# A change to a kernel

A Trainium2 kernel in raw Bass. Each change is traced through the code before it is run; then its result is given, and at the end why.

## The inputs

From the reference program:

~~~python
D_MODEL = 1024
BATCH = 1
SEQ = 2048
DEPTH = 2
GRID_W = 64
CTX_LEN = 256
N_MIXERS = 2
N_A = (DEPTH + 1) // 2
N_B = DEPTH // 2
N_HEADS = 8
NOPE_DIM = 128
ROPE_DIM = 64
V_DIM = 128
Q_LORA = 384
KV_LORA = 256
ATTN_W = N_HEADS * V_DIM
MLA_IN = Q_LORA + KV_LORA + ROPE_DIM + ATTN_W
ROPE_BASE = 10000.0
Q_BLOCK = 128
CONV_W = D_MODEL
CONV_K = 31
CONV_PAD = CONV_K // 2
EPS = 1e-6
kernel_name = "hybrid_mla_conformer_prefix_dit"
_drawn_inputs = setup_inputs
def setup_inputs(seed: int = 0) -> dict:
    key = jax.random.key(seed)
    ks = iter(jax.random.split(key, 32))
    f32 = jnp.float32
    def nrm(shape, scale):
        return jax.random.normal(next(ks), shape, f32) * scale
    d = D_MODEL
    return {
        "x": nrm((BATCH, SEQ, d), 1.0),
        "c": nrm((BATCH, d), 1.0),
        "ctx": nrm((BATCH, CTX_LEN, d), 1.0),
        "c_ctx": nrm((d,), 1.0),
        "w_mod": nrm((DEPTH, d, 3 * d), 0.3 * d ** -0.5),
        "b_mod": nrm((DEPTH, 3 * d), 0.01),
        "g_pre": 1.0 + nrm((DEPTH, d), 0.02),
        "g_post": 1.0 + nrm((DEPTH, d), 0.02),
        "mla_w_in": nrm((N_A, d, MLA_IN), d ** -0.5),
        "mla_g_q": 1.0 + nrm((N_A, Q_LORA), 0.02),
        "mla_w_uq": nrm((N_A, Q_LORA, N_HEADS * (NOPE_DIM + ROPE_DIM)), Q_LORA ** -0.5),
        "mla_g_kv": 1.0 + nrm((N_A, KV_LORA), 0.02),
        "mla_w_ukv": nrm((N_A, KV_LORA, N_HEADS * (NOPE_DIM + V_DIM)), KV_LORA ** -0.5),
        "mla_w_o": nrm((N_A, ATTN_W, d), ATTN_W ** -0.5),
        "cv_w_in": nrm((N_B, d, 3 * CONV_W), d ** -0.5),
        "cv_w_dw": nrm((N_B, CONV_K, 1, CONV_W), CONV_K ** -0.5),
        "cv_b_dw": nrm((N_B, CONV_W), 0.01),
        "cv_g_ln": 1.0 + nrm((N_B, CONV_W), 0.02),
        "cv_b_ln": nrm((N_B, CONV_W), 0.01),
        "cv_w_o": nrm((N_B, CONV_W, d), CONV_W ** -0.5),
    }
def setup_inputs(seed=0):
    import zlib
    import numpy as np
    out = dict(_drawn_inputs(seed))
    spreads = {}
    factors = {'ctx': 5.01,
     'c_ctx': 3.106,
     'b_mod': 3.262,
     'g_pre': 8.0,
     'g_post': 8.0,
     'mla_g_q': 8.0,
     'mla_g_kv': 8.0,
     'cv_b_dw': 46.778,
     'cv_g_ln': 35.909,
     'cv_b_ln': 64.0}
    for name, (base, spread) in spreads.items():
        noise = np.random.default_rng([zlib.crc32(name.encode()), seed]).standard_normal(out[name].shape)
        drawn = base * np.exp(spread * noise) if base else spread * noise
        out[name] = __import__('jax').numpy.asarray(drawn.astype(out[name].dtype))
    for name, factor in factors.items():
        out[name] = (out[name] * factor).astype(out[name].dtype)
    return out
~~~

## The kernel

This version passes the check below. Parts that the changes do not touch are left out, as marked.

~~~python
import itertools
from contextlib import ExitStack
import numpy as np
import concourse.bass as bass
from concourse import mybir
F32 = mybir.dt.float32
F32R = mybir.dt.float32r
ALU = mybir.AluOpType
ACT = mybir.ActivationFunctionType
AXX = mybir.AxisListType.X
P = 128
D = 1024
KD = D // P
SEQ, CTX = 2048, 256
TOK = SEQ + CTX
BLK = 512
NBLK = SEQ // BLK
HEADS, NOPE, ROPE, VDIM = 8, 128, 64, 128
QL, KVL = 384, 256
KQ, KKV = QL // P, KVL // P
CONV_K, PAD = 31, 15
PHASES = 8
CCH = P // PHASES
NCOL = SEQ // PHASES
# ... lines 25 to 29 left out
NCHUNK = 5
# ... lines 31 to 35 left out
class Chain:
    def __init__(self, eng, sem, base=0):
        self.eng, self.sem, self.base, self.n = eng, sem, base, 0
    def __call__(self, ins):
        self.n += 1
        ins.then_inc(self.sem, 1)
        self.eng.wait_ge(self.sem, self.base + self.n)
class Net:
    def __init__(self, nc, stack):
        self.nc, self.stack = nc, stack
    def sem(self, name):
        return self.nc.alloc_semaphore(name=name)
    def sems(self, name, n):
# ... lines 49 to 54 stand in the diff
TURN_AT = ((2, 8, 9), (4, 9, 10), (6, 7, 9))
# ... lines 56 to 64 left out
def placed(nc, name, shape, dtype, at):
    with ExitStack() as st:
        if at:
            st.enter_context(nc.sbuf_tensor("to_" + name, [P, at // 4], F32))
        return st.enter_context(nc.sbuf_tensor(name, shape, dtype))
def load_first(nc, net, sp, pieces):
    for x in pieces:
        if x < 2 * NCHUNK:
            dst, src, sem = ((net.kr_raw, net.kr, net.s_krin), (net.k_raw, net.kn[0], net.s_k1))[x // NCHUNK]
# ... lines 74 to 79 left out
def first_high(nc, net, act, step):
    if step == 0:
        act.wait_ge(net.s_krin, 16 * NCHUNK)
        nc.scalar.activation(net.krhi[:], net.kr_raw[:], ACT.Copy).then_inc(net.s_krhi, 1)
    if step == 1:
        act.wait_ge(net.s_k1, 16 * NCHUNK)
        for c in range(NCHUNK):
            nc.scalar.activation(net.khi[:, chunk(c)], net.k_raw[:, chunk(c)], ACT.Copy).then_inc(net.s_khi, 1)
    if step == 2:
        act.wait_ge(net.s_q[0], 48)
        nc.scalar.activation(net.qhi[:, 0], net.qst[:, 0], ACT.Copy).then_inc(net.s_qhi, 1)
        nc.scalar.activation(net.qr_hl[:, 0], net.qrst[:, 0], ACT.Copy).then_inc(net.s_qhi, 1)
def first_low(nc, net, dve, step):
    if step == 0:
        dve.wait_ge(net.s_krhi, 1)
        nc.vector.tensor_tensor(net.krlo[:], net.kr_raw[:], net.krhi[:].bitcast(F32), ALU.subtract).then_inc(net.s_kr, 1)
    if step == 1:
        for c in range(NCHUNK):
            dve.wait_ge(net.s_khi, c + 1)
            nc.vector.tensor_tensor(net.klo[:, chunk(c)], net.k_raw[:, chunk(c)], net.khi[:, chunk(c)].bitcast(F32),
                                    ALU.subtract).then_inc(net.s_klo, 1)
    if step == 2:
        dve.wait_ge(net.s_qhi, 2)
        nc.vector.tensor_tensor(net.qlo[:, 0], net.qst[:, 0], net.qhi[:, 0].bitcast(F32), ALU.subtract)
        nc.vector.tensor_tensor(net.qr_hl[ROPE:P, 0], net.qrst[ROPE:P, 0], net.qr_hl[ROPE:P, 0].bitcast(F32),
                                ALU.subtract).then_inc(net.s_qlo, 1)
# ... lines 106 to 111 left out
def heads_low(nc, net, dve, p):
    dve.wait_ge(net.s_ohi, p + 1)
    nc.vector.tensor_tensor(net.o_lo[:, p % 2], net.o_raw[:, p % 2], net.o_hi[:, p % 2].bitcast(F32),
                            ALU.subtract).then_inc(net.s_olo, 1)
def w_o0_high(nc, net, act, k):
    act.wait_ge(net.s_w0[k], 16)
    nc.scalar.activation(net.w0hi[:, k], net.w0raw[:, k], ACT.Copy).then_inc(net.s_w0hi, 1)
def w_o0_low(nc, net, dve, k):
# ... lines 120 to 125 stand in the diff
    nc.tensor.matmul(out, whi, xhi, start=first, stop=False)
    nc.tensor.matmul(out, whi, xlo, start=False, stop=False)
    return nc.tensor.matmul(out, wlo, xhi, start=False, stop=last)
# ... lines 129 to 153 left out
def front(nc, net):
# ... lines 155 to 163 left out
        kind, i = name[0], int(name[1])
# ... lines 165 to 167 left out
        if kind in "RG":
# ... lines 169 to 190 left out
    with nc.cleanup_on_exit(), ExitStack() as st:
# ... lines 192 to 195 left out
        whi, wlo = sb("whi", [P, 3, D], F32R), sb("wlo", [P, 3, D], F32R)
# ... lines 197 to 205 left out
        raw = lat[:, 0:6 * BLK].rearrange("p (m n) -> p m n", m=6)
        xn = lat[:, 6 * BLK:11 * BLK].rearrange("p (m n) -> p m n", m=5)
# ... lines 208 to 219 left out
        msum = sb("msum", [P, MOD_FIRST, 2])
# ... lines 221 to 227 stand in the diff
        s_st, s_rst = net.s_st, net.sems("fr_rstored", 2)
        s_c, s_again = net.sems("fr_c_in", 2), net.sems("fr_mod_again", 2)
        (s_small, s_gains, s_csilu, s_mdot, s_mod, s_amul, s_add, s_whi, s_wlo, s_ss, s_rt, s_rx, s_slice, s_h,
         s_hhi, s_hlo, s_out, s_eva, s_evd, s_sq, s_ssum, s_sum, s_root, s_rinv, s_xn, s_xhi, s_xlo, s_cs, s_rob,
         s_rope, s_kr, s_krot, s_const, s_xr, s_rxst, s_rxin, s_xsq, s_xadd, s_xroot, s_xinv) = (net.sem("fr_" + n) for n in (
# ... lines 233 to 236 left out
        mod, amul, cc = net.mod, net.amul, net.cc
        block = st.enter_context(nc.Block())
# ... lines 239 to 493 left out
            def w_high(g):
                n = width_of(seq[g][1])
                act.wait_ge(s_w[g % 3], 16 * (g // 3 + 1))
                if 3 <= g < KD + 2:
                    act.wait_ge(s_slice, g - 2)
                elif g >= 3:
                    act.wait_ge(s_out, first_out[g - 2])
                nc.scalar.activation(whi[:, g % 3, 0:n], w_slot(g)[:, 0:n], ACT.Copy).then_inc(s_whi, 1)
# ... lines 502 to 662 left out
            def w_low(g):
                n = width_of(seq[g][1])
                dve.wait_ge(s_whi, g + 1)
                nc.vector.tensor_tensor(wlo[:, g % 3, 0:n], w_slot(g)[:, 0:n], whi[:, g % 3, 0:n].bitcast(F32),
                                        ALU.subtract).then_inc(s_wlo, 1)
# ... lines 668 to 811 left out
def attention(nc, net):
# ... lines 813 to 819 left out
    WO = 256
    TB = WO // P
    NT = SEQ // P
    RB = BLK // P
    WO_HIGH, WO_LOW, POOL_LOW = 7, 2, 2
    with nc.cleanup_on_exit(), ExitStack() as st:
        to = lambda n, s, at: placed(nc, "ao_" + n, s, F32, at)
        whi, wlo, ohi, olo = net.w0hi, net.w0lo, net.o_hi, net.o_lo
        hb, x1b = to("hb", [P, 4, BLK], 49152), to("ob", [P, 2, D], 57344)
        gpd, ytmp = to("gp", [P, D], 65536), to("tmp", [P, D], 69632)
        xt, junk = to("x", [P, 4, D], 73728), to("junk", [P, D], 124928)
        ss, rr, sx, rx = (to(n, [P, NT], 90112 + 4 * NT * i) for i, n in enumerate(("ss", "rr", "sx", "rx")))
        xn = to("xn", [P, 2 * RB, D], 161792)
        hlast = net.h1raw[:, HOMES[NBLK - 1]]
# ... lines 834 to 850 left out
        og = sb("og", [P, 2, BLK])
# ... lines 852 to 858 stand in the diff
        MCOL = TOK - (NCHUNK - 1) * BLK
# ... lines 860 to 862 left out
        s_g = net.sems("at_g_in", 2)
        s_ogst = net.s_ogst
        s_wmod = net.sems("at_wmod_in", 2)
# ... lines 866 to 876 left out
        s_x, s_st, s_hst = net.sems("ao_x_in", 4), net.sems("ao_stored", 2), net.sems("ao_h_stored", 4)
        s_wlo, s_olo, s_wlo_first, s_olo_first = net.s_w0lo, net.s_olo, net.sem("w_o0_low_first"), net.sem("og_low_first")
        (s_gpd, s_y, s_ss, s_rt, s_rs, s_tmp, s_x1, s_sx, s_rtx, s_rx, s_xn, s_To, s_hid,
# ... lines 880 to 885 stand in the diff
        def index(h, j):
            return h * NBH + j
# ... lines 888 to 891 left out
        def tail(i):
# ... lines 893 to 900 stand in the diff
            return (t, range(2 * i, 2 * i + 2)) if 0 <= t < LB and i < KD // 2 else (t, range(0))
        def width(t):
            return BLK if t < LB else BLK - P
# ... lines 904 to 942 left out
        def _(sp):
# ... lines 944 to 1008 left out
            for n in range(NT):
                if n % TB == 0 and n and n // TB + 1 < NT // TB:
                    p = n // TB + 1
                    sp.wait_ge(s_y, n)
# ... lines 1013 to 1021 stand in the diff
                        store_h(t, k)
                sp.wait_ge(s_x1, n + 1)
                sp.dma_start(net.x1[n * P:(n + 1) * P, :], x1b[:, n % 2]).then_inc(s_st[n % 2], 16)
                if n + 4 < NT:
# ... lines 1026 to 1031 left out
        def _(pe):
# ... lines 1033 to 1124 left out
            def turn(t, k):
# ... lines 1126 to 1131 left out
                for r in range(width(t) // P):
                    mm = nc.tensor.transpose(To[:, n % 2, r * P:(r + 1) * P],
                                             xn[:, t % 2 * RB + r, k * P:(k + 1) * P], net.ident[:])
                mm.then_inc(s_To, 1)
# ... lines 1136 to 1142 stand in the diff
                        c = slice(h * BLK, (h + 1) * BLK)
                        for k in range(KD):
                            pe.wait_ge(net.s_w0hi, k + 1)
                            nc.tensor.matmul(yo[:, n, c], ohi[:, p, k, tok], whi[:, k, c], start=k == 0, stop=False)
                            nc.tensor.matmul(yo[:, n, c], olo[:, p, k, tok], whi[:, k, c], start=False, stop=False)
                for h in range(2):
                    c = slice(h * BLK, (h + 1) * BLK)
                    for k in range(KD):
                        if n == 0:
                            pe.wait_ge(s_wlo_first if k < POOL_LOW else s_wlo, k + 1 if k < POOL_LOW else k + 1 - POOL_LOW)
# ... lines 1153 to 1173 stand in the diff
                act.wait_ge(s_k, h * 16)
                if not (isinstance(h, int) and h == 0):
                    act.wait_ge(s_qk, h * (NBH * QT * NCHUNK) - (NCHUNK - 1 - c))
                nc.scalar.activation(khi[:, chunk(c)], kst[:, chunk(c)], ACT.Copy).then_inc(s_khi, 1)
# ... lines 1178 to 1270 left out
            def stat(n):
# ... lines 1272 to 1278 stand in the diff
                act.wait_ge(s_x1, n + 1)
                act.wait_ge(s_ss, n + 1)
                nc.scalar.activation(junk[:], x1b[:, n % 2], ACT.Square, accum_out=sx[:, n:n + 1]).then_inc(s_sx, 1)
                act.wait_ge(s_sx, n + 1)
                root_mean(nc, net, rx[:, n:n + 1], sx[:, n:n + 1], D).then_inc(s_rtx, 1)
            def modulated(t, k):
                n = t * KD + k
                act.wait_ge(s_To, n + 1)
                if n >= 4 and t < LB:
                    act.wait_ge(s_hst[n % 4], 16 * (n // 4))
                w = width(t)
# ... lines 1290 to 1314 stand in the diff
            def k_low(h, c):
                dve.wait_ge(s_khi, h * NCHUNK + (c + 1))
                nc.vector.tensor_tensor(klo[:, chunk(c)], kst[:, chunk(c)], khi[:, chunk(c)].bitcast(F32),
                                        ALU.subtract).then_inc(s_klo, 1)
# ... lines 1319 to 1433 left out
            def residual(n):
# ... lines 1435 to 1441 stand in the diff
                if n >= 2:
                    dve.wait_ge(s_st[n % 2], 16 * (n // 2))
                nc.vector.tensor_tensor(x1b[:, n % 2], ytmp[:], xt[:, n % 4], ALU.add).then_inc(s_x1, 1)
            def normalise(n):
                dve.wait_ge(s_rtx, n + 1)
                nc.vector.reciprocal(rx[:, n:n + 1], rx[:, n:n + 1]).then_inc(s_rx, 1)
                dve.wait_ge(s_rx, n + 1)
# ... lines 1449 to 1454 stand in the diff
            dve.wait_ge(s_gpd, 16)
# ... lines 1456 to 1466 stand in the diff
            def gate(h, j):
# ... lines 1468 to 1504 left out
def convolution(nc, net, hhi, hlo, z0, zs, qs):
    GROUPS = D // P
# ... lines 1507 to 1509 left out
    W = NCOL
    TB = W // P
    NB = SEQ // W
    HK = KD // 2
    PARTS = P // PHASES
    EACH = D // PARTS
    with nc.cleanup_on_exit(), ExitStack() as st:
# ... lines 1517 to 1526 left out
        warm, ss, rr, gln, bln = (at_byte(n, [P, w], CW_HOME + 11776 + 32 * i) for i, (n, w) in enumerate((
            ("warm", 2), ("ss", 2), ("rr", 2), ("gln", KD), ("bln", KD))))
        xt, ob = at_byte("x", [P, 2, D], 32768), at_byte("ob", [P, 2, D], 53248)
        gp, tmp, junk = (at_byte(n, [P, D], 40960 + 4096 * i) for i, n in enumerate(("gp", "tmp", "junk")))
# ... lines 1531 to 1535 left out
        whi, wlo = sb("whi", [P, 3, D], F32R), sb("wlo", [P, 3, D], F32R)
        sig = sb("sig", [P, 2, BLK])
        ub = sb("ub", [P, 2, PHASES, BLK // PHASES])
        raw = sb("raw", [P, 4, NCOL])
        HALO = OFFS // 2
        uhi, ulo = (sb(n, [P, 2, NCOL + 2 * HALO], F32R) for n in ("uhi", "ulo"))
# ... lines 1542 to 1547 left out
        bdw = sb("bdw", [P, GROUPS * CH])
# ... lines 1549 to 1555 stand in the diff
        s_ubst, s_zst = net.sems("ci_product_stored", 2), net.sems("ci_z_stored", 2)
        s_band = net.sems("ci_band_in", 3)
        s_raw, s_zr, s_acc = net.sems("ci_raw_in", 4), net.sems("ci_z_in", 2), net.sems("ci_acc_stored", 2)
        (s_const, s_pad, s_whi, s_wlo, s_ab, s_g, s_sig, s_mul, s_uhi, s_ulo, s_bhi, s_blo, s_cv,
         s_z, s_zero, s_z0, s_d, s_zs, s_dsq, s_qs, s_ut, s_tap, s_turn, s_gate) = (net.sem("ci_" + n) for n in (
             "const", "pad", "whi", "wlo", "ab", "g", "sig", "mul", "uhi", "ulo", "bhi", "blo",
             "cv", "z", "zero", "z0", "d", "zs", "dsq", "qs", "ut_in", "tap", "turned", "gate"))
        s_h = net.sems("ci_h_in", 2 * (NBLK - 1))
        s_hhi, s_hlo = net.sem("ci_hhi"), net.sem("ci_hlo")
# ... lines 1565 to 1567 left out
        (s_oconst, s_owhi, s_owlo, s_same, s_m, s_all, s_dev, s_m2, s_stat, s_mu, s_rt, s_rs, s_zc, s_zn, s_v, s_vg,
         s_vhi, s_vlo, s_y, s_ss, s_mr, s_rr, s_tmp, s_out) = (net.sem("co_" + n) for n in (
# ... lines 1570 to 1572 left out
        NH = NBLK * KD
        CONST = 48
# ... lines 1575 to 1588 stand in the diff
            return B if (g, s) == (GROUPS - 1, G) else s
        L = GROUPS - 1
        TAIL = ((G, L - 1, 2), (G, L, 0), (C, L, 0), (C, L, 1), (G, L, 1), (C, L, 2), (C, L, 3), (C, L, 4), (G, L - 1, 3),
# ... lines 1592 to 1634 left out
        at = {x: n for n, x in enumerate(sums)}
# ... lines 1636 to 1661 left out
        def columns(dram, g, b):
# ... lines 1663 to 1674 stand in the diff
                _, g, b = x
                m, t = place[x], block_of(b, g)
# ... lines 1677 to 1720 left out
            def load_w1(k):
                if k == 0:
                    sp.wait_ge(s_g, gate_no[G, L, 1] + 1)
                sp.dma_start(net.w1raw[:, k], net.w_o1[:, k]).then_inc(net.s_wo1[k], 16)
            def load_zg(b, k, which):
                dst, src, sem = ((z, net.z_phases, s_zin), (gt, net.gate1, s_gtin))[which]
                sp.dma_start(dst[b % 2][:, k], src[k, :, b].rearrange("g p n -> p g n")).then_inc(
# ... lines 1728 to 1734 stand in the diff
                    sp.wait_ge(s_tap, N_TAP)
                    for k in range(2):
                        sp.wait_ge(s_zst[k], 16 * (nth(L - 1, CH - 1) + 1) // 2)
# ... lines 1738 to 1744 left out
            for x in order:
                kind, g, b = x
                if kind == C:
# ... lines 1748 to 1754 left out
                    if g == L:
                        first_loads(b)
# ... lines 1757 to 1763 stand in the diff
                done = (L if x == TAIL[0] else g) if x == TAIL[0] or x == (G, g, 0) and g < L else None
# ... lines 1765 to 1816 left out
        def _(act):
            def w_high(g, s):
                act.wait_ge(s_w[s], g * 16 + 16)
                if (g, s) == (L, G):
                    act.wait_ge(s_ab, GROUPS * 2 * NBLK)
                elif g:
                    if s == G:
                        act.wait_ge(s_g, g * NBLK)
                    else:
                        act.wait_ge(s_ab, g * 2 * NBLK)
                nc.scalar.activation(whi[:, slot(g, s)], wst[:, s], ACT.Copy).then_inc(s_whi, 1)
            def h_high(n):
                if n >= KD:
                    act.wait_ge(s_h[(n - KD) // 4], 16)
                nc.scalar.activation(h_tile(hhi, n), h_tile(raw_h, n), ACT.Copy).then_inc(s_hhi, 1)
# ... lines 1832 to 1837 left out
            def gate(x):
# ... lines 1839 to 1841 left out
                nc.scalar.activation(ub[:, m % 2].rearrange("p s n -> p n s"),
                                     ps[:, number[x] % 6].rearrange("p (n s) -> p n s", s=PHASES),
# ... lines 1844 to 1849 stand in the diff
                nc.scalar.activation(uhi[:, q % 2, HALO:HALO + NCOL], raw[:, q % 4], ACT.Copy).then_inc(s_uhi, 1)
                act.wait_ge(s_band[n % 3], 16 * (n // 3 + 1))
                nc.scalar.activation(bhi[:, q % 2], band[:, n % 3], ACT.Copy).then_inc(s_bhi, 1)
# ... lines 1853 to 1899 left out
            def stat(b, u):
# ... lines 1901 to 1904 left out
                if n >= 2:
                    act.wait_ge(s_tmp, n - 1)
                nc.scalar.activation(junk[:], yp[:, u], ACT.Square, accum_out=ss[:, u:u + 1]).then_inc(s_ss, 1)
                act.wait_ge(s_ss, n + 1)
                root_mean(nc, net, rr[:, u:u + 1], ss[:, u:u + 1], D).then_inc(s_mr, 1)
            def weights_high(first, last):
# ... lines 1911 to 1924 stand in the diff
                    for y in parts_at(x):
# ... lines 1926 to 1929 left out
                for y in weights_at(x):
# ... lines 1931 to 1948 stand in the diff
                    square_before(TAPPED[i], q)
# ... lines 1950 to 1984 left out
            stat(NB - 1, 1)
# ... lines 1986 to 1992 stand in the diff
                m, n, src = place[x], pair(x), ps[:, number[x] % 6]
                dve.wait_ge(s_ab, 2 * n + 2)
# ... lines 1995 to 2005 left out
            def tap(n):
                i, t = n // CONV_K, n % CONV_K
                g = TAPPED[i]
                u = ut[:, t:t + SEQ]
                if t == 0:
                    dve.wait_ge(s_ut, 16 * (i + 1))
                    if i:
                        dve.wait_ge(s_turn, PHASES * i)
                    nc.vector.tensor_scalar(acc[:], u, tw[:, g, 0:1], tb[:, g:g + 1], ALU.mult, ALU.add).then_inc(s_tap, 1)
                else:
# ... lines 2016 to 2054 left out
            def h_low(n):
                dve.wait_ge(s_hhi, n + 1)
                nc.vector.tensor_tensor(h_tile(hlo, n), h_tile(raw_h, n), h_tile(hhi, n).bitcast(F32),
                                        ALU.subtract).then_inc(s_hlo, 1)
# ... lines 2059 to 2112 left out
            def first_part(step, i):
# ... lines 2114 to 2132 left out
                if step == "low":
# ... lines 2134 to 2149 stand in the diff
            dve.wait_ge(s_zero, 1)
            for x in order:
# ... lines 2152 to 2157 left out
                for y in weights_at(x):
# ... lines 2159 to 2170 stand in the diff
                    nc.vector.tensor_copy(pick[:], phase[:].unsqueeze(2).to_broadcast([P, PHASES, P])).then_inc(s_same, 1)
                if x == (G, L - 1, 3):
# ... lines 2173 to 2235 left out
        @block.tensor
        def _(pe):
# ... lines 2238 to 2256 stand in the diff
                        pe.wait_ge(s_same, 2)
                        nc.tensor.matmul(pall[:, 0:W], same[:].rearrange("p c s -> p (c s)"), mean[:], start=True,
                                         stop=True).then_inc(s_all, 1)
                mm.then_inc(s_g if kind == G else s_ab, 1)
            def convolve(g, q):
# ... lines 2262 to 2266 left out
                for j in range(OFFS):
                    c = slice(j * P, (j + 1) * P)
                    mm = split3(nc, ps[:, 6 + q % 2, 0:NCOL], bhi[:, q % 2, c], blo[:, n % 3, c], uhi[:, q % 2, j:j + NCOL],
# ... lines 2270 to 2309 left out
            for b in range(1, NB):
                for u in range(TB):
# ... lines 2312 to 2315 left out
                    for h in range(2):
                        c = slice(h * BLK, (h + 1) * BLK)
                        for k in range(KD):
# ... lines 2319 to 2322 left out
                            mm = split3(nc, yp[:, u, c], vhi[b % 2][:, k, tok], vlo[b % 2][:, k, tok],
# ... lines 2324 to 2327 left out
def build(nc, io, out):
    with ExitStack() as stack:
        net = Net(nc, stack)
        sb = lambda n, s, d=F32: stack.enter_context(nc.sbuf_tensor(n, s, d))
        scratch = lambda n, s: nc.dram_tensor(n, s, F32, kind="Internal").ap()
        net.x, net.ctx, net.c_cols, net.out = io["x"], io["ctx"], io["c_cols"], out
        net.w_first, net.x_first = io["w_first"], io["x_first"]
        net.x_cols, net.ctx_cols = io["x_cols"], io["ctx_cols"]
        net.w_mod, net.b_mod, net.g_pre, net.g_post = io["w_mod"], io["b_mod"], io["g_pre"], io["g_post"]
        net.c_rows, net.w_modr, net.w_front, net.g_q, net.g_kv = (
            io[n] for n in ("c_rows", "w_modr", "w_front", "g_q", "g_kv"))
        net.w_o0, net.cv_w_in, net.bands, net.b_dw = io["w_o0"], io["cv_w_in"], io["bands"], io["b_dw"]
# ... lines 2340 to 2345 stand in the diff
        net.qr = scratch("q_rope", [HEADS // 2, P, SEQ])
        net.qr_heads = net.qr.rearrange("t (e p) n -> (t e) p n", e=2)
        net.kn = scratch("k_nope", [HEADS, P, TOK])
        net.kr = scratch("k_rope", [P, TOK])
        net.v = scratch("values", [NKT, P, HEADS * VDIM])
        net.og = scratch("attn_gated", [HEADS, P, SEQ])
        net.x1 = scratch("x1", [SEQ, D])
        net.h1 = scratch("h1", [KD, P, SEQ])
        net.u_phases = scratch("u_phases", [KD, P, PHASES, NCOL])
        net.u_rows = scratch("u_rows", [len(TAPPED), P, SEQ])
        net.u_chunks = net.u_phases.rearrange("g (q c) s n -> (g q) (c s) n", c=CCH)
        net.z_phases = scratch("z_phases", [KD, P, PHASES, NCOL])
        net.z_chunks = net.z_phases.rearrange("g (q c) s n -> (g q) (c s) n", c=CCH)
        net.gate1 = scratch("silu_gate1", [KD, P, PHASES, NCOL])
        net.rl_row = scratch("reciprocal_row", [1, BLK])
        net.gp_row = scratch("gate_rows", [2 * KD, P])
        net.gp_flat = net.gp_row.rearrange("(l k) p -> l (k p)", l=2)
        net.ident, net.ones = sb("ident", [P, P]), sb("ones", [P, P])
        net.eps = sb("eps", [P, 1])
        net.phase = sb("phase", [P, PHASES])
        net.s_wo1 = net.sems("w_o1_in", KD)
        net.s_cw = net.sems("cv_w_in", 3)
        net.s_w0, net.s_o = net.sems("w_o0_in", KD), net.sems("og_in", 2)
        net.s_w0hi, net.s_w0lo, net.s_ohi, net.s_olo = (net.sem(n) for n in ("w_o0_high", "w_o0_low", "og_high", "og_low"))
        net.s_st = net.sems("fr_stored", 4)
        net.s_q = net.sems("q_in", 2)
        net.s_k1, net.s_krin, net.s_krhi, net.s_kr, net.s_khi, net.s_klo, net.s_qhi, net.s_qlo = (net.sem(n) for n in (
            "first_k_in", "kr_in", "kr_high", "kr_low", "k_high", "k_low", "q_high", "q_low"))
        net.s_ogst, net.s_rowst = net.sems("og_stored", 2), net.sem("rows_stored")
        net.mod = sb("mod", [P, 6 * KD, 2])
        net.amul = sb("amul", [P, 2, KD, 2])
        net.cc = sb("c_silu", [P, KD, 2])
        net.bm = sb("b_mod", [P, MOD_TILES])
        net.gpre, net.gpost = sb("g_pre", [P, 2, KD]), sb("g_post", [P, 2, KD])
        held = NBLK * KD * BLK * 4
        net.w0hi, net.w0lo, net.w0raw = (placed(nc, n, [P, KD, D], d, at) for n, d, at in (
            ("w_o0_hi", F32R, 0), ("w_o0_lo", F32R, 92160), ("w_o0_raw", F32, 92160)))
        net.o_hi, net.o_lo, net.o_raw = (placed(nc, n, [P, 2, KD, NCOL], d, at) for n, d, at in (
            ("og_hi", F32R, 129024), ("og_lo", F32R, 145408), ("og_raw", F32, 145408)))
        net.khi, net.klo, net.krhi, net.krlo = (placed(nc, n, [P, TOK], F32R, FIRST_HOME + 4 * TOK * i)
                                                for i, n in enumerate(("at_khi", "at_klo", "at_krhi", "at_krlo")))
        net.mod_raw = placed(nc, "w_mod_raw", [P, KD, D], F32, 0)
        net.k_raw, net.kr_raw = (placed(nc, n, [P, TOK], F32, FIRST_HOME + 4 * TOK * i)
                                 for i, n in ((1, "k_raw"), (3, "kr_raw")))
        net.qst, net.qrst, net.qhi, net.qlo, net.qr_hl = (
            placed(nc, n, [P, 2, BLK], d, FIRST_HOME + 16 * TOK + 8 * BLK * i) for i, (n, d) in enumerate((
                ("at_qst", F32), ("at_qrst", F32), ("at_qhi", F32R), ("at_qlo", F32R), ("at_qr", F32R))))
# ... lines 2393 to 2398 stand in the diff
        front(nc, net)
        attention(nc, net)
        convolution(nc, net, hhi, hlo, z0, zs, qs)
def constants():
    half = ROPE // 2
# ... lines 2404 to 2477 left out
~~~

## The check

Each version is built for the chip and then run in the instruction-level simulator with its race detector on. The run must end, and the outputs must be finite and agree with the reference within bounds. A version can fail by a data race, a semaphore race, a deadlock, NaN or inf, wrong values, a read of memory that it has not written, or a refusal by the build. The simulator fills memory that was never written with NaN and refuses most reads of bytes that still belong to an earlier tile. The race detector takes semaphore waits and drains, with what follows from them, as order. Queue order serves between TensorE's matmuls and transposes, except in the row-tile case below; on another engine it does not order a compute instruction's write after an earlier compute instruction's read, whatever the distance. It also counts as data races, when nothing orders them, two engines on one PSUM bank and 32-partition quadrant, reads included; two matmuls from different row tiles of one tiling mode into one bank and quadrant; and two Pool instructions in which different Q7 cores both read or both write the same 16 partitions, the cores being counted from each operand's start partition. A wait on an engine's compute instruction covers its earlier compute instructions. Most reads of SBUF or PSUM bytes last written under another tensor's name are refused, padding included.

## Change 1, to the kernel above

~~~diff
--- before.py
+++ after.py
@@ -49,6 +49,9 @@
         return [self.sem(f"{name}{i}") for i in range(n)]
 CW_HOME = 194560
 HOMES = (0, 1, 3, 2)
+FIRST_WEIGHTS, FIRST_LOWS, FIRST_HIGHS = 209152, (73728, 145408), (167936, 49152)
+FIRST_BLOCKS, SPLIT_BLOCKS = (1, 3, 0, 2), (3, 0, 2, 1)
+FIRST_DONE = (KD - 1, 3)
 FIRST_HOME = 110592
 TAPPED = (0, 2, 4)
 LOAD_AT = ((0, 8), (2, 8), (4, 9))
@@ -120,6 +123,12 @@
     dve.wait_ge(net.s_w0hi, k + 1)
     nc.vector.tensor_tensor(net.w0lo[:, k], net.w0raw[:, k], net.w0hi[:, k].bitcast(F32),
                             ALU.subtract).then_inc(net.s_w0lo, 1)
+def first_tile(halves, k):
+    return halves[k // (KD // 2)][:, k % (KD // 2)]
+def first_step(nc, net, out, side, k):
+    c = slice(k * P, (k + 1) * P)
+    return split3(nc, out, net.first_whi[:, side, c], net.first_wlo[:, side, c], first_tile(net.first_hi, k),
+                  first_tile(net.first_lo, k), k == 0, k == KD - 1)
 def root_mean(nc, net, out, sums, n):
     return nc.scalar.activation(out, sums, ACT.Sqrt, scale=1.0 / n, bias=net.eps[:])
 def split3(nc, out, whi, wlo, xhi, xlo, first, last):
@@ -221,7 +230,7 @@
         sx, rx = sb("sx", [P, R]), sb("rx", [P, R])
         gq, gkv = sb("gq", [P, KQ]), sb("gkv", [P, KKV])
         wst2 = sb("w2", [P, D])
-        ps = st.enter_context(nc.psum_tensor("fr_ps", [P, KD, BLK], F32))
+        ps = net.ps
         SUM = ps[:, 4:6]
         s_xc = net.sems("fr_x_cols_in", KD)
         s_mw, s_w = net.sems("fr_mod_in", MOD_FIRST), net.sems("fr_w_in", 3)
@@ -852,7 +861,7 @@
         wmod = sb("wmod", [P, 2, KD, P])
         gp = sb("gp", [P, 2 * KD])
         gpT = sb("gpT", [2 * KD, P])
-        ps = st.enter_context(nc.psum_tensor("at_ps", [P, 8, BLK], F32))
+        ps = net.ps
         S, T, O = ps[:, 0:NCHUNK], ps[:, NCHUNK:NCHUNK + 2], ps[:, NCHUNK + 2]
         yo, To = ps[:, 0:6].rearrange("p (n h) c -> p n (h c)", h=2), ps[:, 6:8]
         MSTEPS = 3
@@ -880,6 +889,8 @@
          s_Tl) = (net.sem("ao_" + n) for n in (
              "gp", "y", "ss", "rt", "rs", "tmp", "x1", "sx", "rtx", "rx", "xn", "T", "h",
              "T_last"))
+        s_fin = net.sems("ao_first_in", 2)
+        s_fwhi, s_fwlo, s_fhi, s_flo = (net.sem("ao_first_" + n) for n in ("whi", "wlo", "hi", "lo"))
         mod, amul = net.mod, net.amul
         GP_AT, GPT_AT, GPT_AFTER = 11, 15, 6
         block = st.enter_context(nc.Block())
@@ -893,8 +904,11 @@
             p = first_pair[i] + len(PAIRS_AFTER[i]) - 1
             return 2 * p, 2 * p + 1
         LB = NBLK - 1
+        WEIGHTS_AT, PARTS_AT = NT - 4, NT - 2
         HK = KD // 2
-        EARLY = HK + 1
+        EARLY = HK
+        def y_home(n):
+            return n % 3 if n < NT - 1 else 1
         def turned(n, half):
             spot = 2 * n + half - (2 * RB + 1)
             t, i = spot // (2 * RB), spot % (2 * RB)
@@ -1013,9 +1027,18 @@
                     j = p * WO // BLK
                     sp.wait_ge(net.s_ogst[j % 2], 16 * (HEADS * NBLK // 2 - (j < 2)))
                     load_heads(nc, net, sp, p)
-                if n == NT - TB:
+                if n == WEIGHTS_AT - 2:
                     for i in range(3):
                         sp.dma_start(net.cw[:, i], net.cv_w_in[i]).then_inc(net.s_cw[i], 16)
+                if n == PARTS_AT:
+                    t = FIRST_BLOCKS[0]
+                    for k in range(4):
+                        sp.wait_ge(s_hst[k], 16 * (t + 1) * KD // 4)
+                    sp.wait_ge(s_y, n)
+                    for half in range(2):
+                        k = slice(half * HK, (half + 1) * HK)
+                        sp.dma_start(net.first_raw[half][:], net.h1[k, :, t * BLK:(t + 1) * BLK].rearrange("k p n -> p k n")
+                                     ).then_inc(s_fin[half], 16)
                 for spot in ((n - 1, 1), (n, 0)):
                     t, ks = turned(*spot)
                     for k in ks:
@@ -1136,7 +1159,7 @@
             for n in range(NT):
                 pe.wait_ge(s_olo if n // TB else s_olo_first, max(1, n // TB))
                 if n >= 3:
-                    pe.wait_ge(s_tmp, n - 2)
+                    pe.wait_ge(s_tmp, n - 2 if n < NT - 1 else n - 1)
                 p, tok = n // TB % 2, slice((n % TB) * P, (n % TB + 1) * P)
                 if n == 0:
                     for h in range(2):
@@ -1153,21 +1176,30 @@
                             mm = nc.tensor.matmul(yo[:, n, c], ohi[:, p, k, tok], wlo[:, k, c], start=False,
                                                   stop=k == KD - 1)
                         else:
-                            mm = split3(nc, yo[:, n % 3, c], ohi[:, p, k, tok], olo[:, p, k, tok],
+                            mm = split3(nc, yo[:, y_home(n), c], ohi[:, p, k, tok], olo[:, p, k, tok],
                                         whi[:, k, c], wlo[:, k, c], k == 0, k == KD - 1)
                     if h == 1:
                         mm.then_inc(s_y, 1)
                     t, ks = turned(n, h)
                     for k in ks:
                         turn(t, k)
+            pe.wait_ge(s_fwlo, 2)
             for k in range(KD):
+                if k < FIRST_DONE[0]:
+                    pe.wait_ge(s_flo, k + 1)
+                    first_step(nc, net, ps[:, 0], 0, k)
+                else:
+                    first_step(nc, net, ps[:, 1], 1, 0)
                 turn(LB, k)
             pe.wait_ge(s_xn, NT)
+            pe.wait_ge(s_tmp, NT - 1)
             for half in range(2):
                 for k in range(half * HK, (half + 1) * HK):
-                    mm = nc.tensor.transpose(yo[:, 1, k * P:(k + 1) * P], xn[:, (NT - 1) % (2 * RB), k * P:(k + 1) * P],
+                    mm = nc.tensor.transpose(yo[:, 2, k * P:(k + 1) * P], xn[:, (NT - 1) % (2 * RB), k * P:(k + 1) * P],
                                              net.ident[:])
                 mm.then_inc(s_Tl, 1)
+            for k in range(1, FIRST_DONE[1]):
+                first_step(nc, net, ps[:, 1], 1, k)
         @block.scalar
         def _(act):
             def k_high(h, c):
@@ -1272,7 +1304,7 @@
                 act.wait_ge(s_y, n + 1)
                 if n:
                     act.wait_ge(s_sx, n)
-                nc.scalar.activation(junk[:], yo[:, n % 3], ACT.Square, accum_out=ss[:, n:n + 1]).then_inc(s_ss, 1)
+                nc.scalar.activation(junk[:], yo[:, y_home(n)], ACT.Square, accum_out=ss[:, n:n + 1]).then_inc(s_ss, 1)
                 act.wait_ge(s_ss, n + 1)
                 root_mean(nc, net, rr[:, n:n + 1], ss[:, n:n + 1], D).then_inc(s_rt, 1)
             def stat_x1(n):
@@ -1290,25 +1322,44 @@
                 to = hb[:, n % 4] if t < LB else hlast[:, k, 0:w]
                 nc.scalar.activation(to, To[:, n % 2, 0:w], ACT.Identity, scale=amul[:, 1, k, 0:1],
                                      bias=mod[:, 3 * KD + k, 0:1]).then_inc(s_hid, 1)
+            def first_weights_high(i):
+                act.wait_ge(net.s_cw[i], 16)
+                nc.scalar.activation(net.first_whi[:, i], net.cw[:, i], ACT.Copy).then_inc(s_fwhi, 1)
+            def first_high(half):
+                act.wait_ge(s_fin[half], 16)
+                if half == 0:
+                    act.wait_ge(s_To, LB * KD)
+                else:
+                    for k in range(4):
+                        act.wait_ge(s_hst[k], 16 * LB * KD // 4)
+                for k in range(half * HK, (half + 1) * HK):
+                    nc.scalar.activation(first_tile(net.first_hi, k), first_tile(net.first_raw, k), ACT.Copy).then_inc(s_fhi, 1)
             for k in range(WO_HIGH, KD):
                 w_o0_high(nc, net, act, k)
             heads_high(nc, net, act, 1)
             for n in range(NT):
                 if n % TB and n // TB and n // TB + 1 < NT // TB:
                     heads_high(nc, net, act, n // TB + 1)
+                if n == WEIGHTS_AT:
+                    for i in range(2):
+                        first_weights_high(i)
                 t, ks = turned(n, 0)
                 for k in ks:
                     modulated(t, k)
+                if n == PARTS_AT:
+                    first_high(0)
                 stat(n)
                 t, ks = turned(n, 1) if n + 1 < NT else (LB, range(EARLY))
                 for k in ks:
                     modulated(t, k)
                 stat_x1(n)
+                if n == PARTS_AT:
+                    first_high(1)
             for k in range(EARLY, KD):
                 modulated(LB, k)
             act.wait_ge(s_Tl, 1)
             for k in range(HK):
-                nc.scalar.activation(hlast[:, k, BLK - P:BLK], yo[:, 1, k * P:(k + 1) * P], ACT.Identity,
+                nc.scalar.activation(hlast[:, k, BLK - P:BLK], yo[:, 2, k * P:(k + 1) * P], ACT.Identity,
                                      scale=amul[:, 1, k, 0:1], bias=mod[:, 3 * KD + k, 0:1])
         @block.vector
         def _(dve):
@@ -1435,7 +1486,7 @@
                 dve.wait_ge(s_rt, n + 1)
                 nc.vector.reciprocal(rr[:, n:n + 1], rr[:, n:n + 1]).then_inc(s_rs, 1)
                 dve.wait_ge(s_rs, n + 1)
-                nc.vector.scalar_tensor_tensor(out=ytmp[:], in0=yo[:, n % 3], scalar=rr[:, n:n + 1], in1=gpd[:],
+                nc.vector.scalar_tensor_tensor(out=ytmp[:], in0=yo[:, y_home(n)], scalar=rr[:, n:n + 1], in1=gpd[:],
                                                op0=ALU.mult, op1=ALU.mult).then_inc(s_tmp, 1)
                 dve.wait_ge(s_tmp, n + 1)
                 dve.wait_ge(s_x[n % 4], 16 * (n // 4 + 1))
@@ -1449,6 +1500,11 @@
                 if n >= 2 * RB:
                     dve.wait_ge(s_To, (n // RB - 1) * KD)
                 nc.vector.tensor_scalar(xn[:, n % (2 * RB)], x1b[:, n % 2], rx[:, n:n + 1], None, ALU.mult).then_inc(s_xn, 1)
+            def first_low(half):
+                for k in range(half * HK, (half + 1) * HK):
+                    dve.wait_ge(s_fhi, k + 1)
+                    nc.vector.tensor_tensor(first_tile(net.first_lo, k), first_tile(net.first_raw, k),
+                                            first_tile(net.first_hi, k).bitcast(F32), ALU.subtract).then_inc(s_flo, 1)
             for k in range(WO_LOW, KD):
                 w_o0_low(nc, net, dve, k)
             heads_low(nc, net, dve, 1)
@@ -1456,11 +1512,20 @@
             for n in range(NT):
                 if n % TB and n // TB and n // TB + 1 < NT // TB:
                     heads_low(nc, net, dve, n // TB + 1)
+                if n == WEIGHTS_AT:
+                    for i in range(2):
+                        dve.wait_ge(s_fwhi, i + 1)
+                        nc.vector.tensor_tensor(net.first_wlo[:, i], net.cw[:, i], net.first_whi[:, i].bitcast(F32),
+                                                ALU.subtract).then_inc(s_fwlo, 1)
+                if n == PARTS_AT:
+                    first_low(0)
                 residual(n)
                 normalise(n)
+                if n == PARTS_AT:
+                    first_low(1)
             dve.wait_ge(s_Tl, 2)
             for k in range(HK, KD):
-                nc.vector.tensor_scalar(hlast[:, k, BLK - P:BLK], yo[:, 1, k * P:(k + 1) * P], amul[:, 1, k, 0:1],
+                nc.vector.tensor_scalar(hlast[:, k, BLK - P:BLK], yo[:, 2, k * P:(k + 1) * P], amul[:, 1, k, 0:1],
                                         mod[:, 3 * KD + k, 0:1], ALU.mult, ALU.add)
         @block.gpsimd
         def _(pool):
@@ -1549,7 +1614,7 @@
         zb = sb("zb", [P, 2, NCOL])
         ut = sb("ut", [P, SEQ + 2 * PAD + 2])
         acc = sb("acc", [P, SEQ])
-        ps = st.enter_context(nc.psum_tensor("ci_ps", [P, 8, BLK], F32))
+        ps = net.ps
         yp = ps[:, 0:4].rearrange("p (u h) n -> p u (h n)", u=2)
         pst, pall = [ps[:, 7], ps[:, 6]], ps[:, 6]
         s_w = net.s_cw
@@ -1575,14 +1640,15 @@
         def home(b):
             return HOMES[b]
         def split_behind(n):
-            m = KD + 4 * (n + 1)
-            return (range(KD, KD + 4), range(KD + 4, m + 4)) if n == 0 else (range(m, min(m + 4, NH)), range(0))
+            return range(KD + 4 * (n - 1), KD + 4 * n) if 1 <= n <= 2 * (NBLK - 1) else ()
+        def split_weights(g, s):
+            return 3 * g + s - 1
         block = st.enter_context(nc.Block())
         B, A, G, C = range(4)
         def h_tile(t, n):
-            return t[:, home(block_of(n // KD)), n % KD]
+            return t[:, home(SPLIT_BLOCKS[n // KD]), n % KD]
         def block_of(i, g=0):
-            return (i + NBLK - 1) % NBLK if g == 0 else i
+            return FIRST_BLOCKS[i] if g == 0 else i
         def nth(g, q):
             return BY_PE.index(g) * CH + q
         def slot(g, s):
@@ -1663,12 +1729,14 @@
             return dram[g, :, :, b * (BLK // PHASES):(b + 1) * (BLK // PHASES)]
         @block.sync
         def _(sp):
-            for b in range(NBLK - 1):
+            for i, b in enumerate(SPLIT_BLOCKS[1:]):
+                if i:
+                    sp.wait_ge(s_ab, 2)
                 for half in range(2):
                     k = slice(half * KD // 2, (half + 1) * KD // 2)
                     sp.dma_start(raw_h[:, home(b), k], net.h1[k, :, b * BLK:(b + 1) * BLK].rearrange("k p n -> p k n")
-                                 ).then_inc(s_h[2 * b + half], 16)
-                if b == 0:
+                                 ).then_inc(s_h[2 * i + half], 16)
+                if i == 0:
                     for dst, src in ((bdw, net.b_dw), (tw, net.tap_w), (tb, net.tap_b)):
                         sp.dma_start(dst[:], src).then_inc(s_const, 16)
             def store_u(x):
@@ -1728,7 +1796,7 @@
                     s_last[which] if k.start == L else sem[b % 2], 16)
             def first_loads(q):
                 if q == 1:
-                    sp.wait_ge(s_wlo, 3 * GROUPS)
+                    sp.wait_ge(s_wlo, split_weights(L, G))
                     for dst, src in ((gln[:], net.g_ln), (bln[:], net.b_ln)):
                         sp.dma_start(dst, src).then_inc(s_oconst, 16)
                 if q == 5:
@@ -1757,7 +1825,8 @@
                     continue
                 n = 2 * b + kind
                 if kind != G and g < L and n < 3:
-                    sp.wait_ge(s_wlo, g * 3 + (n + 1))
+                    if g or n == G:
+                        sp.wait_ge(s_wlo, split_weights(g, n))
                     load_w(sp, g + 1, n)
                 if kind == A:
                     store_u(x)
@@ -1844,6 +1913,8 @@
                                      ACT.Silu).then_inc(s_gate, 1)
             def high_parts(g, q):
                 n = nth(g, q)
+                if n == 0:
+                    act.wait_ge(s_pad, 1)
                 act.wait_ge(s_raw[q % 4], BY_PE.index(g) * 32 + 16 * (q // 4 + 1))
                 if n >= 2:
                     act.wait_ge(s_cv, n - 1)
@@ -1911,14 +1982,9 @@
                 for k in range(first, last):
                     act.wait_ge(net.s_wo1[k], 16)
                     nc.scalar.activation(owhi[:, k], ow_raw[:, k], ACT.Copy).then_inc(s_owhi, 1)
-            w_high(0, B)
-            for n in range(4):
-                h_high(n)
-            w_high(0, A)
-            for n in range(4, KD):
+            for n in range(KD):
                 h_high(n)
             act.wait_ge(s_const, CONST)
-            act.wait_ge(s_pad, 1)
             for x in order[:-2]:
                 kind, g, b = x
                 if kind == C:
@@ -1931,18 +1997,19 @@
                     w_high(*y)
                 for y in parts_at(x):
                     high_parts(*y)
-                late = split_behind(2 * b + kind) if g == 0 and kind != G else ((), ())
-                for y in late[0]:
-                    h_high(y)
+                if x == (B, 0, 1):
+                    act.wait_ge(s_ab, 2)
+                    w_high(0, G)
+                if g == 0 and kind != G:
+                    for y in split_behind(2 * b + kind):
+                        h_high(y)
                 if kind == B:
                     sigmoid(x)
                 if x == (G, L - 1, 3):
                     weights_high(0, 2)
                 if kind == G:
                     gate(x)
-                for y in late[1]:
-                    h_high(y)
-                if x == (B, g, 0) and g < L:
+                if x == (B, g, 0) and 0 < g < L:
                     w_high(g, G)
                 if x in summed_at:
                     i, q = summed_at[x]
@@ -1986,7 +2053,7 @@
         @block.vector
         def _(dve):
             def w_low(g, s):
-                dve.wait_ge(s_whi, g * 3 + (s + 1))
+                dve.wait_ge(s_whi, split_weights(g, s))
                 nc.vector.tensor_tensor(wlo[:, slot(g, s)], wst[:, s], whi[:, slot(g, s)].bitcast(F32), ALU.subtract).then_inc(s_wlo, 1)
             def product(x):
                 _, g, b = x
@@ -2134,16 +2201,8 @@
                     dve.wait_ge(s_vhi, i + 1)
                     nc.vector.tensor_tensor(vlo[0][:, ks], v[:, ks], vhi[0][:, ks].bitcast(F32),
                                             ALU.subtract).then_inc(s_vlo, 1)
-            w_low(0, B)
-            for n in range(4):
+            for n in range(KD):
                 h_low(n)
-            w_low(0, A)
-            for n in range(4, KD):
-                h_low(n)
-            nc.vector.memset(uhi[:].bitcast(F32), 0.0)
-            nc.vector.memset(ulo[:].bitcast(F32), 0.0).then_inc(s_pad, 1)
-            nc.vector.memset(ut[:, 0:PAD], 0.0)
-            nc.vector.memset(ut[:, PAD + SEQ:], 0.0)
             nc.vector.memset(zs[:], 0.0)
             nc.vector.memset(qs[:], 0.0).then_inc(s_zero, 1)
             dve.wait_ge(s_const, CONST)
@@ -2159,12 +2218,20 @@
                     w_low(*y)
                 for y in parts_at(x):
                     low_parts(*y)
+                if x == (B, 0, 1):
+                    w_low(0, G)
                 if g == 0 and kind != G:
-                    for y in itertools.chain(*split_behind(2 * b + kind)):
+                    for y in split_behind(2 * b + kind):
                         h_low(y)
                 if kind == A:
                     product(x)
-                if x == (A, g, 0) and g < L:
+                if x == (A, 0, 0):
+                    nc.vector.memset(uhi[:].bitcast(F32), 0.0)
+                    nc.vector.memset(ulo[:].bitcast(F32), 0.0).then_inc(s_pad, 1)
+                if x == (A, 0, NBLK - 1):
+                    nc.vector.memset(ut[:, 0:PAD], 0.0)
+                    nc.vector.memset(ut[:, PAD + SEQ:], 0.0)
+                if x == (A, g, 0) and 0 < g < L:
                     w_low(g, G)
                 if x == (G, L, 1):
                     nc.vector.tensor_copy(same[:], phase[:].unsqueeze(1).to_broadcast([P, CCH, PHASES])).then_inc(s_same, 1)
@@ -2238,19 +2305,25 @@
             def product(x):
                 kind, g, b = x
                 n, block = number[x], b if kind == G else block_of(b, g)
-                if b == 0:
-                    pe.wait_ge(s_wlo, g * 3 + (kind + 1))
+                if b == 0 and (g or kind == G):
+                    pe.wait_ge(s_wlo, split_weights(g, kind))
                 if n >= 6:
                     before = products[n - 6]
                     if before[0] == G:
                         pe.wait_ge(s_gate, gate_no[before] + 1)
                     else:
                         pe.wait_ge(s_sig if before[0] == B else s_mul, pair(before) + 1)
+                if g == b == 0 and kind != G:
+                    for k in range(FIRST_DONE[kind], KD):
+                        mm = first_step(nc, net, ps[:, n % 6], kind, k)
+                    mm.then_inc(s_ab, 1)
+                    return
                 for k in range(KD):
-                    if g == 0 and kind == B:
-                        pe.wait_ge(s_hlo, (block + 1) % NBLK * KD + k + 1)
+                    if g == 0 and kind != A:
+                        pe.wait_ge(s_hlo, SPLIT_BLOCKS.index(block) * KD + k + 1)
                     w = slot(g, kind)
-                    mm = split3(nc, ps[:, n % 6], whi[:, w, k * P:(k + 1) * P], wlo[:, w, k * P:(k + 1) * P],
+                    hi, lo = (whi, wlo) if g or kind == G else (net.first_whi, net.first_wlo)
+                    mm = split3(nc, ps[:, n % 6], hi[:, w, k * P:(k + 1) * P], lo[:, w, k * P:(k + 1) * P],
                                 hhi[:, home(block), k], hlo[:, home(block), k], k == 0, k == KD - 1)
                     if x == (G, L, 2) and k == HK - 1:
                         pe.wait_ge(s_m, 1)
@@ -2340,6 +2413,7 @@
         net.tap_w, net.tap_b = io["tap_w"], io["tap_b"]
         net.g_ln, net.b_ln, net.w_o1 = io["g_ln"], io["b_ln"], io["w_o1"]
         net.ident_in, net.phase_in, net.rope_tab = (io[n] for n in ("ident", "phase", "rope_tab"))
+        net.ps = stack.enter_context(nc.psum_tensor("ps", [P, 8, BLK], F32))
         net.x_roots = scratch("x_roots", [NBLK + 1, BLK])
         net.gate0 = scratch("silu_gate0", [HEADS, P, SEQ])
         net.qn = scratch("q_nope", [HEADS, P, SEQ])
@@ -2393,6 +2467,11 @@
         net.h1raw = placed(nc, "h1raw", [P, NBLK, KD, BLK], F32, 0)
         net.cw = placed(nc, "cv_w", [P, 3, D], F32, CW_HOME)
         net.w1raw = placed(nc, "w_o1_raw", [P, KD, D], F32, 0)
+        net.first_whi, net.first_wlo = (placed(nc, "first_" + n, [P, 2, D], F32R, FIRST_WEIGHTS + 8 * D * i)
+                                        for i, n in enumerate(("whi", "wlo")))
+        net.first_raw, net.first_lo, net.first_hi = (
+            [placed(nc, "first_%s%d" % (n, i), [P, KD // 2, BLK], d, at) for i, at in enumerate(homes)]
+            for n, d, homes in (("raw", F32, FIRST_LOWS), ("lo", F32R, FIRST_LOWS), ("hi", F32R, FIRST_HIGHS)))
         hlo, hhi = (placed(nc, n, [P, NBLK, KD, BLK], F32R, at) for n, at in (("h1lo", 0), ("h1hi", held)))
         z0, zs, qs = (placed(nc, n, [P, NCOL], F32, 2 * held + i * 4 * NCOL)
                       for i, n in enumerate(("z_first", "z_sum", "z_square_sum")))
~~~

### Trace

1. Hunks, in order.
- Constants: FIRST_WEIGHTS 209152, FIRST_LOWS, FIRST_HIGHS, block orders, FIRST_DONE (7, 3).
- `first_tile`, `first_step`: split matmuls on new tensors.
- front, attention, convolution: `ps = net.ps`, one PSUM tensor of 8 banks.
- Attention: sems `s_fin`, `s_fwhi`, `s_fwlo`, `s_fhi`, `s_flo`; EARLY 5 to 4; `y_home(15)` = 1.
- SP: cw load at n=10; block 1 of h1 loaded at n=14.
- PE: wait `s_tmp` 14 at n=15; first steps in banks 0 and 1; last transposes in banks 4-5.
- ACT, DVE: split two weight tiles at n=12 and eight h tiles at n=14.
- Convolution: `split_behind`, `split_weights`, h order (3,0,2,1), product order (1,3,0,2), loads behind `s_ab` 2, `s_pad` wait moved, memsets of uhi, ulo and ut moved, g=0 weights A/B from `first_whi/wlo`.
- build: placements.

2. Space. Each weight tensor is 2*1024*4 = 8192 bytes, so the pair ends at 209152+16384 = 225536. Resident tensors before it: ident 512, ones 512, eps and phase about 64, mod 384, amul 128, cc 64, gains 128, bm about 192; about 1984 in all. The end is near 227520, under 229376. The Trainium skill's SBUF page sets 16 KiB aside for descriptor scratch, which would give 212992. Does that bind? Convolution's printed tensors, from 134144 up, include whi/wlo 24576, sig, ub and raw 12288, ut 8320, acc 8192, zb 2048, cw 12288, uhi/ulo about 4 KiB, and bands besides. That is about 206000 before the bands, and three band buffers with their splits (perhaps 20 KB) would take it past 212992. The printed lines thus suggest that the full 224 KiB is in use, though they do not prove it.

3. PSUM in attention. yo homes are bank pairs 0-1, 2-3, 4-5. n=12 uses 0-1, n=13 2-3, n=14 4-5, n=15 now 2-3. Overwriting home 1 needs residual 13 finished: `pe.wait_ge(s_tmp, ... n - 1)` = 14, which is n=13's increment; it follows `s_rt`, so the ACT read is covered as well. The same wait covers n=12 and frees banks 0-1 for the first steps. The last transposes wait `s_tmp` 15, n=14's reader. ACT then reads bank 4 after `s_Tl` 1, DVE bank 5 after 2, while PE continues in bank 1. No shared bank.

4. Accumulation. Side 0 runs k=0..6 in bank 0, side 1 runs k=0, then 1 and 2, in bank 1. Convolution resumes at `range(FIRST_DONE[kind], KD)`: 7 for B, 3..7 for A, in `n % 6` = 0 and 1. Start occurs only at k=0, stop at 7. No other printed matmul touches those banks between. Every k is summed once.

5. SP load at n=14, t=1. It waits each `s_hst` at 16*2*8/4 = 64. Block 2 stores were already issued at n=13: can they supply part of the 64? Their hb tile was written only after `act.wait_ge(s_hst[n % 4], 16 * (n // 4))`, 64 for tiles 16..19. So the fifth store follows the fourth's completion; unambiguous.

6. Destinations. `first_raw[0]` at 73728..81920 is xt slots 0 and 1 (n=12, 13). SP has passed `s_x1` 14, and there are no loads for n+4 ≥ 16. `first_raw[1]` at 145408..153600 is o_lo slot 0, pair 6, read through n=13; `sp.wait_ge(s_y, n)` = 14 closes it. Pair 7 sits in slot 1.

7. `first_hi[0]` at 167936..176128 covers parts of xn slots 1..3, holding n=9..11. ACT waits `s_To` 24, all of block 2 transposed. Live xn slots 4..7 begin at 178176. `first_hi[1]` at 49152..57344 is hb exactly; ACT waits every `s_hst` at 96, and 24 stores over 4 sems give exactly 96.

8. Is there a cycle at n=14? ACT: modulated tiles 22, 23 need `s_hst` 80, stores issued at SP n=13. Then `first_high(0)` needs the SP load, which needs `s_y` 14. DVE `first_low(0)` then residual 14. SP stores tiles 20..23, then waits `s_x1` 15. ACT `first_high(1)` follows `stat_x1(14)`; DVE `first_low(1)` follows normalise 14. PE's `s_flo` waits come after all y matmuls. No cycle. At n=15 PE turn 6 needs ACT tile 4 of block 3, which follows `stat_x1(15)`; DVE supplies that.

9. Weights. cw at 194560..206848 is loaded at n=10, after the pair-6 wait on `s_ogst` and `s_y` 10, so attention's PE work and og stores are done. ACT copies after `s_cw`, DVE subtracts after `s_fwhi`, PE waits `s_fwlo` 2. What attention kept at 209152 and above is left out; by n=12 ACT has `s_y` 12 and `s_x1` 12 behind it.

10. Convolution, h tiles. Block 3 is in home 2, written by attention as hlast. Tiles 8..11 (block 0, home 0) at (A,0,0) write hhi 65536..73728, stopping just below `first_lo[0]` at 73728. Tiles 12..15 would hit it, but at (B,0,1) ACT first does `act.wait_ge(s_ab, 2)`. Block 2's raw load covers 49152..65536, hence `first_hi[1]`; SP waits `s_ab` 2 for i=1. s_h indices 0..5 match `(n - KD)//4`. split_behind covers 8..31 for n=1..6. PE waits by `SPLIT_BLOCKS.index(block)`; for B blocks 3, 0, 2 these are indices 0, 1, 2, each split before use. G waits for index 3 where needed.

11. Weight slots. whi presumably starts at 134144, slot G at 142336..146432, crossing `first_lo[1]` at 145408. Written only after `s_ab` 2; w_low follows `s_whi`. split_weights gives (0,G)=1, (1,B)=2, (7,G)=22, equal to the number of splits. Dropping the wait before loading cw[0] and cw[1] at g=0 is sound: their readers ended in attention.

12. Moved memsets. uhi and ulo come after product (A,0,0), which waits `s_ab` 2; first ACT writer waits `s_pad`. The ut memsets at (A,0,3) now carry no increment, where `s_zero` once covered them. The first tap reads those margins on DVE, and the skill's VectorE page says queue order does not make such a read safe. The tap waits on `s_ut`, whose load follows all g=0 `store_u` stores. A later DVE increment is probably awaited in between: w_low(1,B) feeds PE through `s_wlo` 2, whose product DVE waits for. Where tap 0 stands is left out, so this stays a residual risk.

13. Remaining overlays: sig by the same estimate occupies 158720..162816, clear of both first tiles. Band and bdw/tw/tb addresses and early band loads are left out.

14. Weighing: no printed line fails. The riskiest new access is ACT's write of tiles 12..15 over `first_lo[0]`, closed by `act.wait_ge(s_ab, 2)`. Next come the ut margins and unseen early loads, possible data races. The forecast is a pass.

Verdict before the run: it passes the check (chance of passing: 76 in 100).

### Result

The version failed with a data race.

~~~text
RaceCondition: Single-core race (core 0)
READ(ci_ut) without proper synchronization with prior op WRITE(ci_ut) which is DVE instruction #2446, but this READ is only synchronized with DVE instructions through #2445.
Prior Instruction I-24531 : DVE Memset out=[dt.float32@ci_ut_set:[[2080, 128], [1, 15]]] mode=Const constant=0 
Current Instruction I-24538 : DVE TensorScalarPtr wait:S[ci_ut_in]>=16 out=[dt.float32@ci_acc_set:[[2048, 128], [1, 2048]]] in=[dt.float32@ci_ut_set:[[2080, 128], [1, 2048]], dt.float32@ci_tap_w_set:[[248, 128], [1, 1]], dt.float32@ci_tap_b_set:[[8, 128], [1, 1]]] op0=AluOpType.mult reverse0=False op1=AluOpType.add reverse1=False apply_transpose=False is_tensor_scalar_addr=False is_scalar_tensor_tensor=False is_tensor_tensor_scan=False negate_second_output=False  update:S[ci_tap]++1
~~~

## Trying a fix

Step 12 found this: read I-24538, tap 0 waiting on `ci_ut_in`, is ordered only through DVE #2445, one short of memset #2446 of `ut`'s 15 left columns. The unnamed right-edge memset comes right after that one. An increment on it, awaited by DVE, covers both.

~~~diff
--- before.py
+++ after.py
@@ -2231,5 +2231,6 @@
                 if x == (A, 0, NBLK - 1):
                     nc.vector.memset(ut[:, 0:PAD], 0.0)
-                    nc.vector.memset(ut[:, PAD + SEQ:], 0.0)
+                    nc.vector.memset(ut[:, PAD + SEQ:], 0.0).then_inc(s_zero, 1)
+                    dve.wait_ge(s_zero, 2)
                 if x == (A, g, 0) and 0 < g < L:
                     w_low(g, G)
~~~

The second edge memset raises `s_zero` to 2, and DVE waits for it before any tap, so both edges are complete. That increment follows `dve.wait_ge(s_zero, 1)`, so older waits for 1 stay unambiguous. The wait depends only on DVE and cannot deadlock. The risks are a left-out increment of `s_zero` and a later overlay race that this first stop hid; both look smaller than the gain. Chance of passing: 85 in 100.

The patched version passed the check.

The run confirms that ordering the edge memsets before tap 0 removes the race and that the check finds no other fault behind it; the patched version was not run on a chip. The patch cures the fault and undoes nothing of the change. With the increment kept, `dve.wait_ge(s_zero, 2)` in the `t == 0` branch of `tap` would also order the read.

## Why change 1 failed

The rule comes from the check: order is semaphore waits and drains with what follows from them, and a wait on an engine's compute instruction covers its earlier compute instructions. Before the change both edge memsets stood ahead of the `qs` memset, whose increment `dve.wait_ge(s_zero, 1)` awaited.

On a chip, the VectorE page warns of stale same-engine reads after writes, but measured that one intervening DVE op removes the effect. The second memset always intervenes before tap 0. The right margin is first read at t = 16, behind many taps. So harm is unlikely; not run.

The trace in hindsight. Step 12 went wrong. It found the moved memsets and their lost increment, then set the race aside with "A later DVE increment is probably awaited in between: w_low(1,B) feeds PE". No wait was traced from an increment behind the memsets to tap 0. In the printed DVE loop `w_low(*y)` for a block stands before `product(x)` and the memsets, so a split issued in that same block cannot cover them. The tap's own printed wait at i == 0 is `dve.wait_ge(s_ut, 16 * (i + 1))`, and its data comes from the products, which precede the memsets. Step 14 then ranked these margins below an access that a line had closed.

Step 12 also had the first tap read both margins; tap 0 reads `ut[:, 0:SEQ]`, so only the left one. Step 13 checked only `sig`: on its own estimate, `raw` would span 166912 to 171008, over `first_hi[0]` from 167936. The patched version, whose placements are the same, passed, so no fault showed there.

To carry over. When a memset moves away from an awaited increment, find an increment on a compute instruction of its engine, at or after its new place, that the first reader's waits reach, even on the same VectorE queue, where a drain between them also serves. A load that depends only on the instruction before the memset does not cover it.
